# A change to a kernel

A Trainium2 kernel in raw Bass. Each change is traced through the code before it is run; then its result is given, and at the end why.

## The inputs

From the reference program:

~~~python
D_MODEL = 1024
BATCH = 1
SEQ = 256
DEPTH = 2
CHUNK = 64
GLA_HEADS = 4
GLA_DK = 64
GLA_DV = 128
GLA_RANK = 16
GLA_TAU = 16.0
RET_HEADS = 4
RET_DK = 128
RET_DV = 128
ROPE_BASE = 10000.0
D_FF = 2816
N_EXPERTS = 8
TOP_K = 2
D_FF_EXPERT = 1408
EPS = 1e-6
GLA_QK = GLA_HEADS * GLA_DK
GLA_V = GLA_HEADS * GLA_DV
RET_QK = RET_HEADS * RET_DK
RET_V = RET_HEADS * RET_DV
MIX_WIDTH = GLA_V + RET_V
IN_SPLITS = (GLA_QK, GLA_QK, GLA_V, GLA_V, GLA_RANK, RET_QK, RET_QK, RET_V, RET_V)
IN_WIDTH = sum(IN_SPLITS)
N_DENSE = (DEPTH + 1) // 2
N_MOE = DEPTH // 2
F32 = jnp.float32
CTX_LEN = 256
GRID_W = 64
MLA_HEADS = 8
QK_NOPE_DIM = 64
QK_ROPE_DIM = 32
QK_HEAD_DIM = QK_NOPE_DIM + QK_ROPE_DIM
V_HEAD_DIM = 64
Q_LORA_RANK = 256
KV_LORA_RANK = 128
MLA_OUT = MLA_HEADS * V_HEAD_DIM
CONV_DIM = 512
CONV_K = 3
D_IN = Q_LORA_RANK + KV_LORA_RANK + QK_ROPE_DIM + 3 * CONV_DIM
KV_COL_START = Q_LORA_RANK
KV_COL_END = Q_LORA_RANK + KV_LORA_RANK + QK_ROPE_DIM
N_MOD = 9
def setup_inputs(seed=0):
    out = dict(first_inputs(seed))
    for name, value in second_inputs(seed + 1).items():
        if name != "x":
            out[name + "_2"] = value
    return out
def setup_inputs(seed=0):
    import zlib
    import numpy as np
    out = dict(_drawn_inputs(seed))
    spreads = {}
    factors = {'norm_mix_g': 3.209,
     'norm_ffn_g': 2.944,
     'gla_b_alpha': 4.683,
     'gla_norm_g': 8.0,
     'ret_gn_g': 4.386,
     'ret_gn_b': 4.281,
     'ctx_2': 3.833,
     'b_ada_2': 3.21,
     'q_norm_w_2': 8.0,
     'kv_norm_w_2': 8.0}
    for name, (base, spread) in spreads.items():
        noise = np.random.default_rng([zlib.crc32(name.encode()), seed]).standard_normal(out[name].shape)
        drawn = base * np.exp(spread * noise) if base else spread * noise
        out[name] = __import__('jax').numpy.asarray(drawn.astype(out[name].dtype))
    for name, factor in factors.items():
        out[name] = (out[name] * factor).astype(out[name].dtype)
    return out
~~~

## The kernel

This version passes the check below. Parts that the changes do not touch are left out, as marked.

~~~python
import math
from contextlib import ExitStack
import numpy as np
import concourse.bass as bass
from concourse import mybir
F32 = mybir.dt.float32
F32R = mybir.dt.float32r
I32 = mybir.dt.int32
U32 = mybir.dt.uint32
ALU = mybir.AluOpType
ACT = mybir.ActivationFunctionType
AX = mybir.AxisListType
P = 128
D = 1024
KT = D // P
SEQ = 256
# ... lines 17 to 29 left out
EXPERTS = 8
# ... lines 31 to 40 left out
MOE = "ffn1.1"
# ... lines 42 to 55 left out
for _n, _w in TABLES:
# ... lines 57 to 60 left out
def route_tables():
    s = np.arange(P)
    first = np.broadcast_to(SEQ * np.arange(EXPERTS)[None, :], (P, EXPERTS))
# ... lines 64 to 105 left out
COL = {}
_at = 0
for _n, _w in VECTORS:
    COL[_n] = _at
    _at += _w
N_COLS = _at
PACKS = -(-N_COLS // P)
def program(nc, a, out):
    ctx = ExitStack()
    with ctx:
# ... lines 116 to 125 left out
        X, _ = at("residual", 4096, [P, KT, 512])
# ... lines 127 to 129 left out
        RAW, _ = at("weights_raw", 3 * 2816, [P, 3, 2816])
        WS, ws_at = at("weights_split", 6 * FFN_GROUP, [P, 3, 2, FFN_GROUP], F32R)
        AH, ah_at = at("ada_halves", 3 * 1024, [P, 2, 4, 3 * P])
        AROW, _ = at("ada_rows", 384, [P, 3 * P])
        TAB, _ = at("tables", TABLE_W, [P, TABLE_W])
        MX, mx_at = at("mix_extra", 2048, [P, 2048])
        SUMS = [[at(f"ada_sums{i}{s}", 384, [P, 3 * P], F32, mx_at + 768 * i + 384 * s)[0] for s in range(2)] for i in range(2)]
        COLS, _ = at("vector_columns", PACKS * P, [P, PACKS * P])
        MOD1, _ = at("mod_first", 96, [P, 96])
        MOD2, _ = at("mod_second", 288, [P, 144, 2])
        COND1, _ = at("cond_first", 8, [P, KT])
        COND2, _ = at("cond_second", 16, [P, KT, 2])
        TRIG, trig_at = at("trig", 512, [P, 2, SEQ])
        CONDP1, _ = at("cond_first_padded", KT * 32, [P, KT, 32], F32, g_at + 2 * GT * 512 - 256)
        CONDP2, _ = at("cond_second_padded", KT * 32, [P, KT, 32], F32, trig_at)
        RS, _ = at("rstd", 512, [P, 512])
        AB, _ = at("norm_scale", 16, [P, KT, 2])
        HG, _ = at("half_gate", 16, [P, KT, 2])
        WAL, _ = at("w_alpha", 512, [16, DEPTH, 256])
        ROUT, _ = at("router_w", 64, [P, KT, EXPERTS])
        SMALL, _ = at("small", 96, [P, 96])
        IDX, _ = at("expert_index", 16, [P, 2, EXPERTS], U32)
        RANK_EXPERT, _ = at("rank_expert", EXPERTS, [P, EXPERTS], I32)
        BLOCKS, _ = at("block_tables", EXPERTS + MOE_BLOCKS, [P, EXPERTS + MOE_BLOCKS])
        PACK, _ = at("vector_rows", 512, [P, PACKS, P], F32, mx_at)
        AF = [at(f"ada_first{i}", KT * D, [P, KT, D], F32, w)[0] for i, w in enumerate((hn_at, g_at))]
        TOKX, _ = at("token_rows", 2048, [P, 2, D], F32, g_at + KT * D)
        TOKC, _ = at("context_rows", 2048, [P, 2, D], F32, g_at + 4096)
        ROWF = [at(f"first_rows{i}", 512, [P, 512], F32, w)[0] for i, w in enumerate((trig_at, mx_at + 1280))]
        POSI, _ = at("positions", 256, [1, SEQ], I32, mx_at + 512)
        POSF, _ = at("positions_float", 256, [1, SEQ], F32, mx_at + 768)
        ANG, _ = at("angles", 768, [P, 3, SEQ], F32, mx_at + 1024)
        QT, _ = at("gla_q", 512, [P, 2, SEQ], F32, g_at)
        KG, _ = at("gla_k", 512, [P, 2, SEQ], F32, g_at + 512)
        VG, _ = at("gla_v", 1024, [P, 2, 512], F32, g_at + 1024)
        RG_G, _ = at("gla_gate", 1024, [P, 4, SEQ], F32, g_at + 2048)
        RQ, _ = at("ret_q", 1024, [P, 4, SEQ], F32, g_at + 3072)
        RK, _ = at("ret_k", 1024, [P, 4, SEQ], F32, g_at + 4096)
        RV, _ = at("ret_v", 1024, [P, 2, 512], F32, g_at + 5120)
        RG_R, _ = at("ret_gate", 1024, [P, 4, SEQ], F32, g_at + 6144)
        GA, _ = at("gla_rank", 256, [16, SEQ], F32, g_at + 7168)
        GD, _ = at("gla_decay", 3584, [P, 7, 512], F32, g_at + 7424)
        QF, _ = at("gla_products", 2048, [P, 4, 512], F32, hn_at + 2048)
        KD, _ = at("gla_key_decayed", 1024, [P, 2, 512], F32, hn_at + 6144)
        SG, _ = at("gla_state", 768, [P, 3, 2, P], F32, hn_at + 7168)
        SC, _ = at("gla_scores", 1024, [P, 8, P], F32, mx_at)
        KR, _ = at("ret_key_rows", 1024, [P, 2, 4, P], F32, mx_at + 1024)
        QD, _ = at("ret_q_decayed", 1024, [P, 4, SEQ], F32, g_at)
        SR, _ = at("ret_scores", 1024, [P, 2, 4, P], F32, g_at + 6144)
        OG, _ = at("gla_out", 1024, [P, 4, SEQ], F32, g_at + 8448)
        OR, _ = at("ret_out", 1024, [P, 4, SEQ], F32, g_at + 9472)
        SR2 = [at(f"ret_state{i}", 512, [P, 4, P], F32, g_at + w)[0] for i, w in enumerate((2048, 2560, 10496))]
        MIXG, _ = at("gla_split", 2048, [P, 2, 4, SEQ], F32R, g_at)
        MIXR, _ = at("ret_split", 2048, [P, 2, 4, SEQ], F32R, g_at + 3072)
        SQO, _ = at("out_squares", 1024, [P, 1024], F32, ring_at)
        RTO, _ = at("out_rstd", 1024, [P, 8, P], F32, ring_at + 1024)
        HROW = [at(f"token_rows_split{i}", 2048, [P, 2, D], F32R, hn_at + 2048 + 4096 * i)[0] for i in range(2)]
        XB = [at(f"block_split{i}", 2048, [P, 2, KT, P], F32R, hn_at + 4096 * i)[0] for i in range(2)]
        W2R, _ = at("expert_down", W2_PAIRS * 2 * D, [P, W2_PAIRS, 2, D], F32, g_at)
        HID, _ = at("block_hidden", FFN_GROUP, [P, FFN_GROUP], F32, g_at + W2_PAIRS * 2 * D)
        HIDT, _ = at("block_hidden_turned", FFN_GROUP, [P, GT, P], F32, g_at + W2_PAIRS * 2 * D + FFN_GROUP)
        RTAB, _ = at("route_tables", 2 * P, [P, 2 * P], F32, trig_at + 256)
        YS, _ = at("block_out_split", 2048, [P, 2, D], F32R, ring_at)
        ROUTE, _ = at("routing", 512, [P, 512], F32, mx_at)
        GATES, _ = at("expert_gates", 768, [P, MOE_DENSE, SEQ], F32, mx_at + 512)
        GATE_DIAG, _ = at("gate_diagonals", 768, [P, MOE_DENSE, 2, P], F32, mx_at + 1280)
        PICK, _ = at("block_pick", 512, [P, 2, 2 * P], F32R, mx_at)
        SQUARES, _ = at("end_squares", 4096, [P, 2, KT, SEQ], F32, hn_at)
        END_DIAG, _ = at("end_diagonal", 256, [P, SEQ], F32, mx_at + 1280)
        PLACE = [at(f"block_place{i}", 256, [P, SEQ], F32R, mx_at + 512 + 256 * i)[0] for i in range(2)]
        SLOT_ROWS, _ = at("slot_rows", 512, [P, 2, SEQ], F32, mx_at + 1280)
        FIRST, _ = at("first_choice_place", 256, [P, SEQ], F32, mx_at + 1792)
# ... lines 202 to 204 left out
        CQ, _ = at("latents", 1536, [P, 3, 512], F32, g_at + 6160)
        CNQ, _ = at("q_latent_split", 2048, [P, 2, 2, 512], F32R, ring_at)
        CNK, _ = at("kv_latent_split", 1024, [P, 2, 512], F32R, g_at + 10240)
        KPE, _ = at("rope_key", 512, [QK, 512], F32, mx_at)
        CY, _ = at("conv_out", 1024, [P, 2, 512], F32, mx_at + 512)
        CV = [CY[:, 0, :], CY[:, 1, :], GC[0][:, :], GC[1][:, :]]
        RS2, _ = at("rstd_kv", 512, [P, 512], F32, mx_at + 1536)
        QH, _ = at("mla_q", 4096, [QK, 8, 512], F32, g_at)
        KH, _ = at("mla_k", 4096, [QK, 8, 512], F32, g_at + 4096)
        VH, _ = at("mla_v", 2048, [P, 4, 512], F32, g_at + 8192)
        PR, _ = at("mla_probs", 2048, [P, 4, 512], F32, ring_at)
        PT = [at(f"mla_probs_t{i}", 1024, [P, 2, 4, P], F32, w)[0] for i, w in enumerate((mx_at + 512, g_at + 10240))]
        DG, _ = at("mla_sum_diagonals", 512, [P, 4, P], F32, mx_at)
        XT, _ = at("final_rows", 2048, [P, 2, D], F32, g_at)
        XF, _ = at("final_columns", 2048, [P, KT, SEQ], F32, g_at + 2048)
        PS = [ctx.enter_context(nc.psum_tensor(f"bank{i}", [P, 512], F32)) for i in range(8)]
# ... lines 221 to 232 left out
        ada_used = sem("ada_used")
        ada_copied = sem("ada_copied")
        cond_padded = sem("cond_padded")
        ada_done = sem("ada_done")
# ... lines 237 to 242 left out
        mod_ready = sem("mod_ready")
# ... lines 244 to 257 left out
        vector_steps = sem("vector_steps")
# ... lines 259 to 283 left out
        S = stage
# ... lines 285 to 289 left out
        def load(w, c0, n, kts, cuts, k0=0):
# ... lines 291 to 313 left out
        for layer in range(DEPTH):
# ... lines 315 to 335 left out
        for layer in range(DEPTH):
# ... lines 337 to 352 left out
            phase(f"ffnb.{layer}")
            loop_blocks(2)
        last_unit = {}
        for i, u in enumerate(units):
            last_unit[u[0]] = i
        def ffn_weights(name):
            i = int(name[-1])
            if name == "ffn1.0":
                gate, upw, dn = a["ffn_w1"][0], a["ffn_w3"][0], a["ffn_w2"][0]
            else:
                x = "1" if name.startswith("ffna") else "2"
                both = a[f"w_ffn{x}_in_2"][i]
# ... lines 365 to 388 stand in the diff
                return g * (2 * self.per) + (2 * (self.chunks + c) + h + 1)
            def done(self, g, c):
# ... lines 391 to 403 stand in the diff
            b, ks, cs, kts, cols = units[v]
            return raw_block(b % 3, kts, cols)[:, ks, cs]
# ... lines 406 to 413 left out
        def mod1(layer, chunk, k):
            return MOD1[:, layer * 48 + chunk * 8 + k:layer * 48 + chunk * 8 + k + 1]
        def mod2(layer, chunk, k, s):
            return MOD2[:, layer * 72 + chunk * 8 + k, s:s + 1]
        def tab(name, rows=P):
            c, w = TABLE_AT[name]
            return TAB[0:rows, c:c + w]
        def col(name, i=0, n=1, rows=P):
            return COLS[0:rows, COL[name] + i:COL[name] + i + n]
        ORDER = []
        for layer in range(DEPTH):
            ORDER += [f"in1.{layer}", f"out1.{layer}", f"ffn1.{layer}"]
        for layer in range(DEPTH):
# ... lines 427 to 429 left out
        for name in ORDER:
# ... lines 431 to 433 left out
            elif name in FFN:
                turns, T, _ = FFN[name]
# ... lines 436 to 461 left out
        for name in ["start"] + ORDER:
            turns = FFN[name][0] if name in FFN and name != MOE else 1
# ... lines 464 to 488 left out
        def _(sp):
# ... lines 490 to 494 left out
            def load_block(n):
                w, c0, cols, kts, k0 = blocks[n]
# ... lines 497 to 509 left out
            def load_ffn(name):
                turns = FFN[name][0]
                u0, n0 = PH[name]
                gate, up, down = ffn_weights(name)
# ... lines 514 to 525 left out
            def load_experts():
# ... lines 527 to 529 left out
                for g in range(MOE_DENSE):
                    e = ranked(g)
                    gate, up = (a[w][0][e].rearrange("(k p) n -> p k n", p=P) for w in ("moe_w1", "moe_w3"))
# ... lines 533 to 608 left out
        def _(pe):
# ... lines 610 to 668 left out
            def norm(stage, T):
                ready, added, seg, turns = SQ[stage]
# ... lines 671 to 673 left out
                pe.wait_ge(square_added, added + 6 * turns)
                for t in range(tiles):
                    mm(PS[6][:, 0:tiles], RS[:, t * P:(t + 1) * P], pick(t), start=t == 0, stop=False)
                for s in range(seg):
                    pe.wait_ge(square_ready, ready + 7 * turns + s + 1)
# ... lines 679 to 683 left out
                mm(PS[5][:, 0:T], tab("ones"), RS[:, 0:T], start=True, stop=True).then_inc(rstd_spread, 1)
# ... lines 685 to 699 left out
            def ffn(name):
                turns, T, n_ada = FFN[name]
# ... lines 702 to 707 left out
                for g in range(turns):
                    for p in range(30):
# ... lines 710 to 724 left out
                        if n_ada:
                            ada_sums(g, ADA[name], p)
            def ada_sums(g, x, p):
                for c in range(x.per):
                    if p == x.sum_at[4 * c + 3] + 2:
                        if c == 0:
# ... lines 731 to 739 stand in the diff
                x, x0 = ADA[MOE], XU[MOE] + MOE_DENSE * KT
                def ada_rows(n, h):
                    pe.wait_ge(ada_half[h], 16 * (x.chunks + n + 1))
# ... lines 743 to 745 left out
                def ada_turned(n):
                    pe.wait_ge(ada_copied, x.copied + n + 1)
                    pe.wait_ge(mod_ready, x.mods + n)
# ... lines 749 to 798 left out
                def turn(b):
                    for c, (c0, cn) in enumerate(UP_CHUNKS):
                        pe.wait_ge(S["moe_hidden"], 3 * b + c + 1)
                        if c == 0 and b == 0:
                            pe.wait_ge(mod_ready, x.mods + x.n_turns)
# ... lines 804 to 840 left out
                def dense(g):
                    dr, gh = DR[MOE], GH_AT[MOE]
                    n1, n2 = 1 + 2 * g, 2 + 2 * g
                    for p in range(30):
# ... lines 845 to 874 left out
                        if g == 0 and p == 10:
                            pe.wait_ge(S["moe_routed"], DIAGONAL)
                            mm(PS[4][:, 0:SEQ], tab("ones"), RS[:, 0:SEQ], start=True, stop=True)
                            mm(PS[4][:, SEQ:512], tab("ones"), FIRST[:, :], start=True, stop=True).then_inc(S["moe_products"], 1)
                        if g == MOE_DENSE - 1 and p == 25:
                            pe.wait_ge(mod_ready, x.mods + n2 + 1)
# ... lines 881 to 914 left out
            def out1(name, layer):
# ... lines 916 to 923 left out
                pe.wait_ge(split_both, u0 + 2)
                for k in order:
# ... lines 926 to 936 stand in the diff
                for m in range(KT):
                    pe.wait_ge(x_updated, XU[name] + seg * (m - 1))
                    unit(u0 + m, (u0 + m) % 3, PS[2 + m % 2][:, 0:T], (hn(0, T), hn(1, T)))
# ... lines 940 to 945 left out
            mm(PS[1][:, 0:SEQ], tab("ones")[0:1, :], POSF[:, :], start=True, stop=True).then_inc(S["positions_spread"], 1)
# ... lines 947 to 955 left out
            for layer in range(DEPTH):
# ... lines 957 to 999 left out
                def outputs(ready, place, scores, values, query, state, signal):
                    pe.wait_ge(*ready)
                    for h in range(HEADS):
                        for t in range(2):
                            b, c0 = PS[place(h)[0]], place(h)[1] + t * P
# ... lines 1005 to 1021 left out
                def sums(ready, place, signal):
# ... lines 1023 to 1075 left out
                for i in range(29):
# ... lines 1077 to 1094 left out
                        unit(u, slot, ps[:, 0:T], (hn(0, T), hn(1, T)))
                    if layer == 0:
                        in_modulation(i)
                    if layer == 0 and i == 3:
                        pe.wait_ge(tokens_loaded, 32)
# ... lines 1100 to 1105 stand in the diff
                norm(f"out1.{layer}", T)
                if layer == 0:
                    wait_h()
                    ffn("ffn1.0")
            def two_norms():
# ... lines 1111 to 1114 left out
                for j, (tile, c, ready) in enumerate(parts):
# ... lines 1116 to 1120 left out
                mm(PS[4][:, 0:SEQ], tab("ones"), END_DIAG[:, :], start=True, stop=True).then_inc(rstd_spread, 1)
                pe.wait_ge(diagonal_ready, n + 2)
                mm(PS[5][:, :], tab("ones"), RS[:, :], start=True, stop=True).then_inc(rstd_spread, 1)
# ... lines 1124 to 1126 left out
            for layer in range(DEPTH):
# ... lines 1128 to 1145 left out
                def latent_spread():
                    pe.wait_ge(S["latent_diagonal"], 2 * (layer + 1))
                    mm(PS[5][:, 0:Tq], tab("ones"), RS[:, 0:Tq], start=True, stop=True)
                    mm(PS[6][:, :], tab("ones"), RS2[:, :], start=True, stop=True).then_inc(S["latent_spread"], 1)
# ... lines 1150 to 1221 left out
                pairs, done = att_pairs(layer), att_first(layer)
                first, per = 2 * done, len(pairs) // 4
# ... lines 1224 to 1269 left out
        def _(act):
            steps = [0]
# ... lines 1272 to 1330 left out
            def ffn(name):
                turns, T, n_ada = FFN[name]
# ... lines 1333 to 1362 left out
            def ada_parts(g, x, p):
                for q, at_unit in enumerate(x.load_at):
                    c, h = q // 2, q % 2
                    if p == at_unit:
                        act.wait_ge(ada_used, x.halves(g, c, h))
                        act.dma_start(AH[:, h, :, :], x.view[g][c, h]).then_inc(ada_half[h], 16)
            def experts():
# ... lines 1370 to 1440 left out
                for b in range(MOE_BLOCKS):
# ... lines 1442 to 1446 left out
                    for c, (c0, cn) in enumerate(UP_CHUNKS):
                        act.activation(HID[:, c0:c0 + cn], PS[c][:, 0:cn], ACT.Silu).then_inc(S["moe_silu"], 1)
# ... lines 1449 to 1471 left out
                for k in range(KT):
                    act.wait_ge(x_updated, x0 + KT * (MOE_BLOCKS - 1) + k + 1)
                    act.activation(SQUARES[:, 0, k, :], X[:, k, 0:SEQ], ACT.Square).then_inc(S["end_squares"], 1)
                    act.activation(SQUARES[:, 1, k, :], X[:, k, 0:SEQ], ACT.Square, scale=col("final_g", k))\
                        .then_inc(S["end_squares"], 1)
            def out_phase(name):
                u0, u1 = PH[name][0], ends[name][0]
                seg = SQ[name][2]
                for u in range(u0, u1):
                    ahead(u, u1 + (0 if name == "out1.1" else 2))
# ... lines 1482 to 1487 stand in the diff
            act.wait_ge(turned_out_cols, 1)
            act.activation(COND1[:, :], col("c", 0, KT), ACT.Silu).then_inc(S["cond_made"], 1)
            act.activation(COND2[:, :, 0], col("c_2", 0, KT), ACT.Silu).then_inc(S["cond_made"], 1)
            act.activation(COND2[:, :, 1], col("c_ctx_2", 0, KT), ACT.Silu).then_inc(S["cond_made"], 1)
            for layer in range(DEPTH):
# ... lines 1493 to 1501 left out
                if layer == 0:
                    for n in range(4):
                        act.wait_ge(first_rows, n + 1)
                        if n >= 2:
                            act.wait_ge(ada_done, n - 1)
                        act.activation(ROWF[n % 2][:, :], PS[(7, 0)[n % 2]][:, :], ACT.Copy).then_inc(first_copied, 1)
                    for h in range(2):
                        act.wait_ge(ada_used, h + 1)
                        act.dma_start(AH[:, h, :, :], in_view[0, h]).then_inc(ada_half[h], 16)
# ... lines 1511 to 1515 left out
                def gate_log():
                    act.wait_ge(S["gate_abs"], layer + 1)
                    link(act.activation(GD[:, 6, :], GD[:, 5, :], ACT.Exp, scale=-1.0))
                    act.activation(GD[:, 6, :], GD[:, 6, :], ACT.Ln, bias=tab("ones")[:, 0:1]).then_inc(S["gate_log"], 1)
# ... lines 1520 to 1545 left out
                def gla_copy():
                    for h in range(HEADS):
                        c = (h // 2) * SEQ
                        x = act.activation(OG[:, h, :], PS[2 + h % 2][:, c:c + SEQ], ACT.Copy, scale=col("gla_norm_g", 4 * layer + h))
                    x.then_inc(S["gla_copied"], 1)
                    roots((S["gla_sums"], layer + 1), 448, 32, S["gla_roots"])
                def roots(ready, place, at_col, signal):
                    act.wait_ge(*ready)
                    act.activation(SMALL[:, at_col:at_col + 8], PS[4][:, place:place + 8], ACT.Sqrt, bias=tab("eps"),
# ... lines 1555 to 1557 left out
                    act.activation(MIXR[:, 0, :, :], OR[:, :, :], ACT.Copy).then_inc(S["ret_high"], 1)
                def trig():
                    if layer == 0:
# ... lines 1561 to 1566 stand in the diff
                for i in range(29):
                    ahead(u0 + i, 10 ** 9)
                    if layer == 0 and 5 <= i <= 12:
# ... lines 1570 to 1576 left out
                    if layer == 0 and 0 <= c < IN_CHUNKS:
                        act.wait_ge(ada_used, 2 * c + h + 3)
                        if c + 1 < IN_CHUNKS:
                            act.dma_start(AH[:, h, :, :], in_view[c + 1, h]).then_inc(ada_half[h], 16)
                        if h == 1:
                            act.wait_ge(ada_done, 4 + c)
                            act.activation(AROW[:, :], PS[4][:, 0:ADA_COLS], ACT.Copy).then_inc(ada_copied, 1)
# ... lines 1584 to 1592 left out
                        what = ((RG_R, RG_G)[i >= U_GG][:, (i - U_RG) % 4, :], ps[:, 0:SEQ], ACT.Silu)
                    if what:
                        act.wait_ge(unit_done, u0 + i + 1)
# ... lines 1596 to 1601 stand in the diff
                out_phase(f"out1.{layer}")
                root(T)
                if layer == 0:
                    norm_high(T, ab, lambda k, s: mod1(0, 3, k))
                    ffn("ffn1.0")
# ... lines 1607 to 1614 left out
            for layer in range(DEPTH):
# ... lines 1616 to 1680 left out
                pairs, done = att_pairs(layer), att_first(layer)
                first, per = 2 * done, len(pairs) // 4
                for n in range(len(pairs) + 2):
# ... lines 1684 to 1704 left out
                    if n >= 2 and (n - 1) % per == 0:
                        j = (n - 1) // per - 1
                        act.wait_ge(S["att_done"], done + n - 1)
# ... lines 1708 to 1718 left out
        def _(pool):
            pool.sem_inc(ada_used, 2)
        @blk.vector
        def _(dve):
            tt, ts, stt = dve.tensor_tensor, dve.tensor_scalar, dve.scalar_tensor_tensor
            steps = [0]
            def link(i):
                i.then_inc(vector_steps, 1)
                steps[0] += 1
                dve.wait_ge(vector_steps, steps[0])
# ... lines 1729 to 1746 left out
            def add_square(m, T, ready, added):
# ... lines 1748 to 1750 left out
                tt(RS[:, 0:T], RS[:, 0:T], square_tile(m, T), ALU.add).then_inc(square_added, 1)
# ... lines 1752 to 1772 left out
            def norm_final(dst, gain, signal, stage=None):
                dve.wait_ge(rstd_spread, norms[0])
                for k in range(KT + 1):
                    if k < KT:
                        stt(dst[:, k, 0:SEQ], X[:, k, 0:SEQ], gain(k), PS[5][:, 0:SEQ], ALU.mult, ALU.mult).then_inc(signal, 1)
                    m = k - 2
                    if stage and m >= 1:
                        add_square(m, SEQ, SQ[stage][0] + m + 1, SQ[stage][1] + m - 1)
            def residual(m, s, ps, gate, prev=None):
                if prev is not None:
# ... lines 1783 to 1807 stand in the diff
                seg = T // 256
                dr, gh, x0 = DR[name], GH_AT[name], XU[name]
                last = name == "ffnb.1"
                ahead(u0 - 1, u0 + 2)
                def turn(g, more):
                    for p in range(30):
# ... lines 1814 to 1826 left out
                        if p >= 2 * GT:
# ... lines 1828 to 1832 left out
                            for s in range(seg):
                                residual(m, s, src[:, s * 256:s * 256 + 256], gate(m, s),
                                         g * (8 * seg) + (x0 + m * seg + s - KT * seg + 1))
                        if n_ada:
                            for q, at_unit in enumerate(ADA[name].sum_at):
                                if p == at_unit:
                                    sum_quarter(g, ADA[name], q)
                        if n_ada and p == 29:
# ... lines 1841 to 1848 stand in the diff
                                   PS[4][:, 0:2 * n_ada].rearrange("p (a b) -> p a b", b=2),
                                   bias.unsqueeze(2).broadcast_to([P, n_ada, 2]), ALU.add).then_inc(mod_ready, 1)
                for g in range(turns):
# ... lines 1852 to 1858 stand in the diff
            def experts(gate, prepare):
                x, x0 = ADA[MOE], XU[MOE] + MOE_DENSE * KT
                r = lambda c, n, t=1: ROUTE[:, c:c + n * t].rearrange("p (t n) -> p t n", t=t) if t > 1 else ROUTE[:, c:c + n]
# ... lines 1862 to 1879 left out
                def place(b):
# ... lines 1881 to 1884 left out
                    stt(PLACE[b % 2][:, :], SLOT_ROWS[:, 1, :], row, FIRST[:, :], ALU.is_equal, ALU.add).then_inc(S["moe_placed"], 1)
# ... lines 1886 to 1898 left out
                def add_modulation(n):
                    dve.wait_ge(ada_done, x.done(n, 0))
                    bias = COLS[:, COL["b_ada_2"] + ADA_TILES * n:COL["b_ada_2"] + ADA_TILES * (n + 1)]
                    tt(MOD2[:, ADA_TILES * n:ADA_TILES * (n + 1), :], PS[6][:, 0:2 * ADA_TILES].rearrange("p (a b) -> p a b", b=2),
                       spread(bias, ADA_TILES, 2), ALU.add).then_inc(mod_ready, 1)
# ... lines 1904 to 1924 left out
                tt(r(80, 8, 2), choice[:, 0:2, :], choice[:, 2:4, :], ALU.add).then_inc(S["moe_routed"], 1)
# ... lines 1926 to 1934 left out
                ts(RANK_EXPERT[:, :], r(216, 8), EXPERTS - 1.0, None, ALU.min).then_inc(S["moe_routed"], 1)
# ... lines 1936 to 2007 left out
                for b in range(MOE_BLOCKS):
# ... lines 2009 to 2012 left out
                    for c, (c0, cn) in enumerate(UP_CHUNKS):
                        dve.wait_ge(S["moe_silu"], 3 * b + c + 1)
                        dve.wait_ge(*((S["moe_up_part"], 2 * b + c + 1) if c < 2 else (unit_done, EXP_U + UP_UNITS * (b + 1))))
                        tt(HID[:, c0:c0 + cn], HID[:, c0:c0 + cn], PS[3 + c][:, 0:cn], ALU.mult).then_inc(S["moe_hidden"], 1)
# ... lines 2017 to 2032 left out
                    if b + 1 == MOE_BLOCKS:
                        next_split[0] = PH["ffna.0"][0]
                        ahead(PH["ffna.0"][0] - 1, PH["ffna.0"][0] + 2)
                        prepare()
                    for h in range(2):
                        dve.wait_ge(S["moe_y_high"], 2 * b + h + 1)
                        c = slice(h * 512, (h + 1) * 512)
                        stt(YS[:, 1, c], PS[4 + h][:, :], SLOT_GATE[:, b % 4:b % 4 + 1], YS[:, 0, c].bitcast(F32),
                            ALU.mult, ALU.subtract).then_inc(S["moe_y_split"], 1)
                b = MOE_BLOCKS - 1
                for k in range(KT):
# ... lines 2044 to 2050 stand in the diff
                    ahead(u, u1 + (0 if name == "out1.1" else 2))
                    m = u - u0
                    if m >= 2:
                        add_square(m - 1, T, SQ[name][0] + m, SQ[name][1] + m - 2)
# ... lines 2055 to 2060 stand in the diff
            dve.wait_ge(S["first_turned"], 1)
            dve.tensor_copy(COLS[:, 0:N_COLS], PS[0][:, 0:N_COLS]).then_inc(turned_out_cols, 1)
            def pad_cond(dst, src, n):
                link(dve.memset(dst[:, :, :], 0.0))
                dve.tensor_copy(dst[:, :, 0:n], src).then_inc(cond_padded, 1)
            def token_columns(banks, at_token, done):
                for b in range(4):
                    dve.wait_ge(turned, done + b + 1)
# ... lines 2069 to 2076 left out
            ts(ANG[:, 0, :], PS[1][:, 0:SEQ], tab("inv_freq"), None, ALU.mult).then_inc(vector_steps, 1)
            steps[0] += 1
            norm_rstd(SEQ)
            dve.wait_ge(ada_done, 4)
            tt(MOD1[:, 0:16], PS[4][:, ADA_COLS:ADA_COLS + 16], col("ada_b", 0, 16), ALU.add).then_inc(mod_ready, 1)
            dve.wait_ge(mod_ready, 1)
# ... lines 2083 to 2100 left out
            for layer in range(DEPTH):
                T = SEQ
                mod = lambda chunk, k=None, layer=layer: (
# ... lines 2104 to 2115 left out
                def gate_abs():
# ... lines 2117 to 2122 left out
                    stt(GD[:, 5, :], GD[:, 4, :], -1.0, GD[:, 4, :], ALU.mult, ALU.max).then_inc(S["gate_abs"], 1)
# ... lines 2124 to 2131 left out
                def gla_products():
# ... lines 2133 to 2137 left out
                    stt(QF[:, 0, :], q, s, GD[:, 0, :], ALU.mult, ALU.mult).then_inc(S["gla_products"], 1)
                    tt(QF[:, 1, :], k, GD[:, 1, :], ALU.mult).then_inc(S["gla_products"], 1)
                    stt(QF[:, 2, :], q, s, GD[:, 1, :], ALU.mult, ALU.mult).then_inc(S["gla_products"], 1)
# ... lines 2141 to 2218 left out
                def ret_centre():
                    dve.wait_ge(S["ret_means"], layer + 1)
                    for j in range(2):
                        o = OR[:, 2 * j:2 * j + 2, :].rearrange("p a b -> p (a b)")
                        stt(o, PS[5 + j][:, :], -1.0 / P, o, ALU.mult, ALU.add).then_inc(S["ret_centred"], 1)
# ... lines 2224 to 2237 left out
                def rope(x, bank, turned_, signal):
# ... lines 2239 to 2244 left out
                    tt(x[:, :, :], x[:, :, :], OR[:, :, :], ALU.add).then_inc(signal, 1)
# ... lines 2246 to 2252 left out
                for i in range(29):
# ... lines 2254 to 2266 left out
                    if dst is not None:
                        dve.wait_ge(unit_done, u0 + i + 1)
                        src = ps[0:16, 0:SEQ] if i == U_GA else ps[:, 0:SEQ]
# ... lines 2270 to 2275 stand in the diff
                        token_columns((2, 3, 6, 7), SEQ, 4)
                    if layer == 0 and 7 <= i <= 13:
                        k = i - 6
# ... lines 2279 to 2281 left out
                        tt(RS[:, SEQ:512], RS[:, SEQ:512], RING[:, k % 2, 0:SEQ], ALU.add).then_inc(context_added, 1)
                if layer == 0:
                    dve.wait_ge(ada_done, 4 + IN_CHUNKS)
                    tt(MOD1[:, 16:48], PS[4][:, ADA_COLS + 16:ADA_COLS + 48], col("ada_b", 16, 32), ALU.add)\
# ... lines 2286 to 2292 stand in the diff
                    norm_apply(T)
                    ffn("ffn1.0", lambda m, s: mod(5, m))
            def columns(chunk, seg, half, layer):
                i = layer * 72 + chunk * 8
                for s in range(seg):
                    scale_columns(MOD2[:, i + 8:i + 16, s], col("norm_w_2", layer * 24 + (chunk // 3) * 8, 8), s)
                    if half:
                        link(ts(HG[:, :, s], MOD2[:, i + 16:i + 24, s], 0.5, None, ALU.mult))
            def prepare():
                dve.wait_ge(mod_ready, ADA[MOE].mods + ADA[MOE].n_turns)
                columns(0, 2, True, 0)
            def two_rstds():
# ... lines 2305 to 2318 left out
                for k in range(KT):
                    stt(X[:, k, 0:SEQ], X[:, k, 0:SEQ], col("final_g", k), PS[4][:, 0:SEQ], ALU.mult, ALU.mult).then_inc(x_updated, 1)
                dve.wait_ge(x_updated, XU["ffna.0"])
            experts(lambda m: mod1(1, 5, m), prepare)
            two_rstds()
            for layer in range(DEPTH):
                T = 512
                Tq = 512 if layer == 0 else SEQ
                def mod(chunk, k, s, layer=layer):
                    i = layer * 72 + chunk * 8 + k
                    return MOD2[:, i, s:s + 1]
# ... lines 2330 to 2358 left out
                for i in range(10):
# ... lines 2360 to 2366 left out
                    if i == 5:
# ... lines 2368 to 2371 left out
                        tt(KPE[r, 0:SEQ], KPE[r, 0:SEQ], CY[r, 0, 0:SEQ], ALU.add).then_inc(S["key_rope_made"], 1)
# ... lines 2373 to 2429 left out
                pairs, done = att_pairs(layer), att_first(layer)
                first, per = 2 * done, len(pairs) // 4
# ... lines 2432 to 2481 left out
~~~

## The check

Each version is built for the chip and then run in the instruction-level simulator with its race detector on. The run must end, and the outputs must be finite and agree with the reference within bounds. A version can fail by a data race, a semaphore race, a deadlock, NaN or inf, wrong values, a read of memory that it has not written, or a refusal by the build. The simulator fills memory that was never written with NaN and refuses most reads of bytes that still belong to an earlier tile. The race detector takes semaphore waits and drains, with what follows from them, as order. Queue order serves between TensorE's matmuls and transposes, except in the row-tile case below; on another engine it does not order a compute instruction's write after an earlier compute instruction's read, whatever the distance. It also counts as data races, when nothing orders them, two engines on one PSUM bank and 32-partition quadrant, reads included; two matmuls from different row tiles of one tiling mode into one bank and quadrant; and two Pool instructions in which different Q7 cores both read or both write the same 16 partitions, the cores being counted from each operand's start partition. A wait on an engine's compute instruction covers its earlier compute instructions. Most reads of SBUF or PSUM bytes last written under another tensor's name are refused, padding included.

## Change 1, to the kernel above

~~~diff
--- before.py
+++ after.py
@@ -365,24 +365,30 @@
                 gate, upw, dn = both[:, 0:D_FF], both[:, D_FF:2 * D_FF], a[f"w_ffn{x}_out_2"][i]
             up = lambda w: w.rearrange("(k p) (g n) -> g p k n", p=P, n=FFN_GROUP)
             return up(gate), up(upw), dn.rearrange("(g k p) n -> g p k n", p=P, k=GT)
-        FFN = {"ffn1.0": (2, 256, 24), "ffn1.1": (EXPERTS, 256, 3), "ffna.0": (2, 512, 24), "ffnb.0": (2, 512, 12),
+        FFN = {"ffn1.0": (2, 256, 12), "ffn1.1": (EXPERTS, 256, 3), "ffna.0": (2, 512, 24), "ffnb.0": (2, 512, 12),
                "ffna.1": (2, 512, 24), "ffnb.1": (2, 256, 0)}
         ADA_TILES = 3
         ADA_COLS = ADA_TILES * P
         IN_CHUNKS = 11
         class AdaTurns:
             def __init__(self, name, chunks, tiles, mods, first):
-                self.name, (turns, T, self.n) = name, FFN[name]
-                self.conds = 1 if name == "ffn1.0" else 2
+                turns, _, self.n = FFN[name] if name in FFN else (1, SEQ, 24)
+                self.name, self.conds = name, 1 if name in ("ffn1.0", "in1.1") else 2
                 self.chunks, self.tiles, self.mods, self.first = chunks, tiles, mods, first
                 self.per, self.n_turns = self.n // ADA_TILES, turns
                 self.copied = IN_CHUNKS
                 self.sum_at = [2 + 25 * q // (4 * self.per) for q in range(4 * self.per)]
                 self.load_at = [0 if q < 2 else self.sum_at[2 * q - 3] + 1 for q in range(2 * self.per)]
-                self.steps = 8 * self.conds - 2
-                w, c0 = (a["ada_w"][1], 0) if name == "ffn1.0" else (a["w_ada_2"][first // 72], first % 72 * P)
+                self.first_block, self.sums = self.conds == 1, SUMS
+                if name == "in1.1":
+                    self.sums = [[RAW[:, i, 2048:2048 + ADA_COLS]] for i in range(2)]
+                    self.sum_at = [2 + q + (q >= 20) for q in range(4 * self.per)]
+                    self.load_at = [0 if q < 2 else self.sum_at[2 * q - 3] + 1 for q in range(2 * self.per)]
+                w, c0 = (a["ada_w"][1], 24 * P * (name == "in1.1")) if self.first_block else (a["w_ada_2"][first // 72], first % 72 * P)
                 self.view = w[:, c0:c0 + turns * self.n * P].rearrange(
                     "(h k p) (g c n) -> g c h p k n", p=P, k=4, g=turns, n=ADA_COLS)
+            def conds_of(self, g, c):
+                return self.conds
             def chunk(self, g, c):
                 return g * self.per + (self.chunks + c)
             def halves(self, g, c, h):
@@ -391,13 +397,12 @@
                 return g * self.per + (4 + self.chunks + c + 1)
         in_view = a["ada_w"][0][:, 15 * P:48 * P].rearrange("(h k p) (c n) -> c h p k n", p=P, k=4, n=ADA_COLS)
         ADA, _chunks, _tiles, _mods, _first = {}, IN_CHUNKS, 48, 2, 0
-        for _n, (_turns, _t, _per) in FFN.items():
-            if _per:
-                x = ADA[_n] = AdaTurns(_n, _chunks, _tiles, _mods, _first)
-                _chunks += _turns * x.per
-                _tiles += _turns * _per
-                _mods += _turns
-                _first += 0 if _n == "ffn1.0" else _turns * _per
+        for _n in ("ffn1.0", "in1.1", "ffn1.1", "ffna.0", "ffnb.0", "ffna.1"):
+            x = ADA[_n] = AdaTurns(_n, _chunks, _tiles, _mods, _first)
+            _chunks += x.n_turns * x.per
+            _tiles += x.n_turns * x.n
+            _mods += x.n_turns
+            _first += 0 if x.first_block else x.n_turns * x.n
         def raw_block(s, kts, n):
             return RAW[:, s, 0:kts * n].rearrange("p (k n) -> p k n", k=kts)
         def unit_raw(v):
@@ -731,9 +736,9 @@
                             pe.wait_ge(mod_ready, g + x.mods)
                         pe.wait_ge(ada_used, x.halves(g, c, 1) + 2)
                         for t in range(ADA_TILES):
-                            for s in range(x.conds):
+                            for s in range(x.conds_of(g, c)):
                                 at_col = x.conds * (ADA_TILES * c + t) + s
-                                i = mm(PS[4][:, at_col:at_col + 1], SUMS[c % 2][s][:, t * P:(t + 1) * P], tab("ones")[:, 0:1],
+                                i = mm(PS[4][:, at_col:at_col + 1], x.sums[c % 2][s][:, t * P:(t + 1) * P], tab("ones")[:, 0:1],
                                        start=True, stop=True)
                         i.then_inc(ada_done, 1)
             def experts():
@@ -926,11 +931,16 @@
                     pe.wait_ge(S["mixed"], 5 * layer + (1 if k >= 4 else k + 2))
                     for m in (0, 1):
                         products(m, k)
+                if layer:
+                    ada_sums(0, ADA["in1.1"], 29)
+                    ada_sums(0, ADA["in1.1"], 30)
                 for m in range(2, KT):
                     pe.wait_ge(x_updated, XU[name] + m - 1)
                     pe.wait_ge(split_both, u0 + m + 1)
                     for k in order:
                         products(m, k)
+                    if layer:
+                        ada_sums(0, ADA["in1.1"], 29 + m)
             def out_phase(name, T):
                 u0, _ = PH[name]
                 seg = T // 256
@@ -1100,6 +1110,8 @@
                         turn_tokens(TOKC, (2, 3, 6, 7))
                     if i in extra:
                         extra[i]()
+                    if layer:
+                        ada_sums(0, ADA["in1.1"], i)
                 posted(27)
                 posted(28)
                 out1(f"out1.{layer}", layer)
@@ -1482,6 +1494,8 @@
                     m = u - u0 - 1
                     if m >= 0:
                         square(m, 256 * seg, XU[name] + seg * (m + 1))
+                    if name == "out1.1":
+                        ada_parts(0, ADA["in1.1"], 30 + m)
                 table(ACT.Sqrt)
                 last_square(name, XU[name] + seg * KT)
             act.wait_ge(S["first_turned"], 1)
@@ -1561,6 +1575,8 @@
                         act.wait_ge(S["angles_made"], 1)
                         for i in range(2):
                             act.activation(TRIG[:, i, :], ANG[:, 1 + i, :], ACT.Sin).then_inc(trig_ready, 1)
+                if layer:
+                    ada_parts(0, ADA["in1.1"], 0)
                 extra = {5: gate_log, 7: decay_exp, 10: gla_keys, 11: trig, 17: ret_keys, 20: ret_copy, 22: ret_squares,
                          23: lambda: roots((S["ret_sums"], layer + 1), 440, 16, S["ret_roots"]), 25: gla_squares,
                          26: gla_copy, 27: ret_split}
@@ -1596,6 +1612,8 @@
                         act.activation(*what).then_inc(drained[i % 2], 1)
                     if i in extra:
                         extra[i]()
+                    if layer and i:
+                        ada_parts(0, ADA["in1.1"], i)
                 for h in range(HEADS):
                     act.wait_ge(S["gla_weighted"], 4 * layer + h + 1)
                     act.activation(MIXG[:, 0, h, :], OG[:, h, :], ACT.Copy).then_inc(S["gla_high"], 1)
@@ -1783,25 +1801,32 @@
                     dve.wait_ge(x_updated, prev)
                 c = slice(s * 256, s * 256 + 256)
                 stt(X[:, m, c], ps, gate, X[:, m, c], ALU.mult, ALU.add).then_inc(x_updated, 1)
+            summed_at = [0, 0]
             def sum_quarter(g, x, q):
                 c, k0 = q // 4, q % 4 * 2
-                base = steps[0] + x.steps * c
-                def step(k, s):
-                    n = x.conds * k + s
-                    return g * (x.steps * x.per) + (base + n + 1 - (n >= 4 * x.conds))
+                conds = x.conds_of(g, c)
                 for k in (k0, k0 + 1):
                     if k % 4 == 0:
                         dve.wait_ge(ada_half[k // 4], g * (16 * x.per) + 16 * (x.chunks + c + 1))
                     if k == 0:
                         dve.wait_ge(ada_done, x.done(g, c - 2))
-                    for s in range(x.conds):
-                        w, cond = AH[:, k // 4, k % 4, :], COND1[:, k:k + 1] if x.conds == 1 else COND2[:, k, s:s + 1]
+                    for s in range(conds):
+                        w, cond = AH[:, k // 4, k % 4, :], (COND1[:, k:k + 1] if x.first_block else COND2[:, k, s:s + 1])
+                        out = x.sums[c % 2][s][:, :]
                         if k == 0:
-                            i = ts(SUMS[c % 2][s][:, :], w, cond, None, ALU.mult)
+                            i = ts(out, w, cond, None, ALU.mult)
                         else:
-                            dve.wait_ge(*((ada_used, x.halves(g, c, 0) + 2) if k == 4 and s == x.conds - 1 else (vector_steps, step(k - 1, s))))
-                            i = stt(SUMS[c % 2][s][:, :], w, cond, SUMS[c % 2][s][:, :], ALU.mult, ALU.add)
-                        i.then_inc(ada_used if k % 4 == 3 and s == x.conds - 1 else vector_steps, 1)
+                            if k == 4 and s == conds - 1:
+                                dve.wait_ge(ada_used, x.halves(g, c, 0) + 2)
+                            else:
+                                dve.wait_ge(vector_steps, summed_at[s])
+                            i = stt(out, w, cond, out, ALU.mult, ALU.add)
+                        if k % 4 == 3 and s == conds - 1:
+                            i.then_inc(ada_used, 1)
+                        else:
+                            i.then_inc(vector_steps, 1)
+                            steps[0] += 1
+                            summed_at[s] = steps[0]
             def ffn(name, gate):
                 turns, T, n_ada = FFN[name]
                 u0, n0 = PH[name]
@@ -1841,8 +1866,8 @@
                             x = ADA[name]
                             dve.wait_ge(ada_done, x.done(g, x.per - 1))
                             if name == "ffn1.0":
-                                tt(MOD1[:, bass.ds(g * 24 + 48, 24)], PS[4][:, 0:24],
-                                   COLS[:, bass.ds(g * 24 + (COL["ada_b"] + 48), 24)], ALU.add).then_inc(mod_ready, 1)
+                                tt(MOD1[:, g * n_ada + 48:(g + 1) * n_ada + 48], PS[4][:, 0:n_ada],
+                                   col("ada_b", 48 + g * n_ada, n_ada), ALU.add).then_inc(mod_ready, 1)
                             else:
                                 bias = COLS[:, bass.ds(g * n_ada + (COL["b_ada_2"] + x.first), n_ada)]
                                 tt(MOD2[:, bass.ds(g * n_ada + x.first, n_ada), :],
@@ -1852,7 +1877,6 @@
                     turn(g, not last or g + 1 < turns)
                 if n_ada:
                     dve.wait_ge(mod_ready, ADA[name].mods + turns)
-                    steps[0] += turns * ADA[name].steps * ADA[name].per
                 if not last:
                     next_split[0] = ends[name][0] + 2
                 dve.wait_ge(x_updated, x0 + turns * KT * seg)
@@ -2044,7 +2068,11 @@
                     dve.wait_ge(S["moe_scattered"], 4 * b + k // 2 + 1)
                     residual(k, 0, PS[(2, 3, 0, 1)[k // 2]][:, k % 2 * SEQ:(k % 2 + 1) * SEQ], gate(k), x0 + KT * (b - 1) + k + 1)
                 dve.wait_ge(x_updated, x0 + KT * MOE_BLOCKS)
-            def out_phase(name, T, gate):
+            def mixer_sums(i):
+                for q, at_unit in enumerate(ADA["in1.1"].sum_at):
+                    if i == at_unit:
+                        sum_quarter(0, ADA["in1.1"], q)
+            def out_phase(name, T, gate, between=None):
                 u0, u1 = PH[name][0], ends[name][0]
                 seg = T // 256
                 for u in range(u0, u1):
@@ -2055,6 +2083,8 @@
                     dve.wait_ge(unit_done, u + 1)
                     for s in range(seg):
                         residual(m, s, PS[(0 if name[:4] == "out1" else 2) + m % 2][:, s * 256:s * 256 + 256], gate(m, s))
+                    if between:
+                        between(m)
                 dve.wait_ge(x_updated, XU[name] + KT * seg)
             dve.wait_ge(start_loaded, 16 * (2 + PACKS))
             dve.tensor_copy(POSF[:, :], POSI[:, :]).then_inc(S["positions_float"], 1)
@@ -2270,6 +2300,8 @@
                         dve.tensor_copy(dst, src).then_inc(drained[i % 2], 1)
                     if i in extra:
                         extra[i]()
+                    if layer:
+                        mixer_sums(i)
                     if layer == 0 and i == 9:
                         angles()
                     if layer == 0 and i == 4:
@@ -2286,7 +2318,12 @@
                         .then_inc(mod_ready, 1)
                 gla_scale()
                 dve.wait_ge(mod_ready, 2)
-                out_phase(f"out1.{layer}", T, lambda m, s: mod(2, m))
+                out_phase(f"out1.{layer}", T, lambda m, s: mod(2, m), (lambda m: mixer_sums(29 + m)) if layer else None)
+                if layer:
+                    x = ADA["in1.1"]
+                    dve.wait_ge(ada_done, x.done(0, x.per - 1))
+                    tt(MOD1[:, 72:96], PS[4][:, 0:24], col("ada_b", 72, 24), ALU.add).then_inc(mod_ready, 1)
+                    dve.wait_ge(mod_ready, x.mods + 1)
                 scale_columns(mod(4), col("norm_ffn_g", 8 * layer, 8), 0)
                 norm_rstd(T)
                 if layer == 0:
~~~

### Trace

1. The hunks, in order.
- Line 365: `ffn1.0` goes from 24 to 12 tiles a turn (per 4). New `in1.1`: one turn, n 24, per 8, conds 1, sums in `RAW[:, i, 2048:2432]`, own `sum_at` and `load_at`, `ada_w[1]` columns 3072 to 6144.
- Line 391: ADA order becomes ffn1.0, in1.1, ffn1.1 and the rest.
- Line 731: `ada_sums` reads `x.sums`, writes `PS[4]` (columns 0 to 23 for `in1.1`), increments `ada_done`.
- Lines 926 and 1100: TensorE calls `ada_sums` in `in1.1` (p = i) and `out1.1` (29, 30, then 29+m).
- Lines 1482, 1561, 1596: ScalarE calls `ada_parts` (loads `AH`, `ada_half`, waits `ada_used`).
- Line 1783: `sum_quarter` counts `vector_steps` directly.
- Lines 1841, 1852: `MOD1` slices of 12; the bulk `steps[0] +=` goes.
- Lines 2044 to 2286: VectorE calls `mixer_sums`, then adds `PS[4][:, 0:24]` into `MOD1[:, 72:96]`.

2. Counts. ffn1.0 has chunks 11, mods 2, and 2 × 4 = 8 chunks. in1.1 has chunks 19, mods 4, 8 chunks. ffn1.1 starts at chunks 27, as before (11 + 16), with mods 5 in place of 4. `mod_ready`: 2 before ffn1.0, 4 after its turns, 5 after the new add. `dve.wait_ge(mod_ready, x.mods + 1)` is 5, and the printed later waits use `x.mods`. Columns: ffn1.0 covers 0 to 2 × 12 × 128 = 3072 and writes `MOD1` 48:60 and 60:72; in1.1 covers 3072 to 6144 and writes 72:96. Chunks 3, 4, 5 of layer 1 are `MOD1` 72:96, and `mod(4)` is read after the wait on 5. The counts agree.

3. ffn1.0 at per 4. `sum_at` = 2 + 25q // 16 gives 2, 3, 5, 6, 8, ..., 25. TensorE runs at `sum_at[4c+3] + 2` = 8, 14, 21, 27, all under 30. For `vector_steps` with conds 1: k = 0, 1, 2 increment, k = 3 increments `ada_used`, k = 4 waits on `ada_used` at `halves + 2`, k = 5 waits on the step of k = 4. That is six increments a chunk, equal to the old `8 * 1 - 2`. With conds 2, k = 4, s = 0 waits on the step of k = 3, s = 0, which was counted. `for g in range(turns)` is a Python loop, so `summed_at` holds plain numbers and the removed bulk addition is replaced exactly.

4. in1.1 schedule. `sum_at[q]` = 2 + q below 20, 3 + q from 20: 2 to 21, then 23 to 34. VectorE gets i = 0 to 28, then 29 + m = 29 to 36. TensorE needs p = 7, 11, 15, 19, 23, 28, 32, 36; i reaches 28 and 29 + m gives 31 to 36. `load_at` for q ≥ 2: 4, 6, ..., 22, 25, 27, 29, 31.

5. Does ScalarE reach p = 29 and 31? The unit loop gives 1 to 28. `out_phase` has `m = u - u0 - 1`, so 30 + m runs from 29 to 36 over eight units. Both loads are issued.

6. Is there a cycle? Load q = 14 (c 7, h 0) at u0 waits `ada_used` at halves(7, 0) = 53, the release of chunk 6 half 0. That is VectorE q = 25 at i = 28, which needs load q = 12 at p = 25. Load q = 15 at u0 + 2 waits on chunk 6 half 1, VectorE q = 27 at m = 1. It needs `unit_done` u0 + 2 and load q = 13, not this load. VectorE q = 28 at m = 2 waits `ada_done` for chunk 5, done by TensorE at i = 28. TensorE chunk 6 at m = 3 waits for VectorE m = 1, chunk 7 at m = 7 for VectorE m = 5. Each wait points backward in the printed lines.

7. `RAW[:, i, 2048:2432]`. `RAW` is three slots of 2816. `raw_block` uses `0:kts * n`. The block widths of `in1.1` and `out1.1` are in left-out lines, so whether a block passes 2048 cannot be read. The name is the same tensor, and k = 0 writes before any read. Earlier use of these bytes belongs to ffn1.0, whose slots could fill 2816; its split readers are left out. The next such loads are the experts, and the ordering lines in `load_experts` are left out. No fault is shown here, and none is excluded.

8. `PS[4]` in the mixer. TensorE now writes `PS[4][:, at_col]` on 128 partitions, all four quadrants, after units 7, 11, 15, 19, 23, 28. Other users of this bank in the same phase: `roots` has `act.activation(SMALL[...], PS[4][:, place:place + 8], ACT.Sqrt, ...)`, called at i = 23 with place 440 after `S["ret_sums"]`, and at i = 26 in `gla_copy` with place 448 after `S["gla_sums"]`. The columns are disjoint from 0:24. The Trainium skill, "PSUM — Partial Sum Buffer", states that two engines on one bank and quadrant collide even at different addresses, and the check counts it so. Each pair needs a semaphore path.

9. Chunk 4, TensorE p = 23, against the ScalarE read at place 440. The read waits only on `S["ret_sums"]`. The ScalarE extras place `ret_squares` at 22 and the roots at 23, so the sums matmul falls in TensorE's iteration 22 or 23; the TensorE `extra` table is left out. In either case `extra[i]()` stands before `ada_sums(0, ADA["in1.1"], i)`, so the p = 23 matmuls are issued after the `ret_sums` increment. That increment does not cover them.

10. Is the write ordered after the read? The only wait before these matmuls is `pe.wait_ge(ada_used, x.halves(g, c, 1) + 2)`, met by VectorE q = 19 at i = 21. VectorE at i = 21 has no printed wait on `ret_roots`, and ScalarE's roots come two iterations later. TensorE unit 23 would wait on a `drained` count of unit 21, which ScalarE signals before `extra[23]`. If the sums stand in iteration 23, only this `ada_used` wait lies between them and the new matmuls. If they stand in 22, the waits of unit 23 are on earlier work. The gap in `sum_at` at i = 22 delays only q ≥ 20, so chunk 4 stays at 23. The write to columns 12 to 14 and the read of 440:448 have no printed order.

11. Chunk 5, p = 28, against the read at 448 (ScalarE i = 26). TensorE waits for VectorE q = 23 at i = 26, and unit 28 for the drain of unit 26, signalled before `extra[26]`. A path through `gla_roots` is not printed. This is a second candidate, met later.

12. The add into `MOD1[:, 72:96]`. It follows `ada_done` at done(0, 7), after the last `PS[4]` write. Bits cleared by other `start=True` matmuls leave the data. Next on TensorE is `norm`, on `PS[6]` and `PS[5]`. The write before chunk 0 is guarded by `pe.wait_ge(mod_ready, g + x.mods)` = 4. This closes. One PSUM input on VectorE, fp32 throughout: legal operands.

13. Weighing. Counts, indices and wait chains close. The first open fault is the unordered pair on `PS[4]` in layer 1: TensorE's chunk 4 matmuls at i = 23 against ScalarE's `roots` read, which does not depend on timing since the detector goes by waits. The pair at i = 28 and the `RAW` tail rank below it. The forecast is a data race, with the reservation that the TensorE `extra` table is left out and could hold an ordering wait.

Verdict before the run: it fails with a data race (chance of passing: 30 in 100).

### Result

The version failed with a data race.

~~~text
PsumBankConflict: PSUM bank conflict (core 0): Activation READ(bank4) and the earlier PE WRITE(bank4) both use PSUM bank 4, partitions 0-31, and nothing orders them: the earlier instruction is PE instruction #3520 and engine Activation is only synchronized with PE instructions through #3517.
Prior Instruction I-5627 :  PE Matmult out=[dt.float32@bank4_set+14:[[512, 128], [1, 1]]] in=[dt.float32@tables_57_set+128:[[2367, 128], [1, 1]], dt.float32@weights_raw_53_set+2304:[[8448, 128], [1, 128]]] start_tensor_calc=True stop_tensor_calc=True tile_size=(128, 128) tile_position=(0, 0)  update:S[ada_done]++1
Current Instruction I-20580 : ACT Activation wait:S[ret_sums]>=2 out=[dt.float32@small_76_set+16:[[96, 128], [1, 8]]] in=[dt.float32@bank4_set+440:[[512, 128], [1, 8]], dt.float32@tables_57_set+2341:[[2367, 128], [1, 1]], 0.0078125, 0] func=ActivationFunctionType.Sqrt  update:S[ret_roots]++1
~~~

## Trying a fix

Steps 9 and 10 found it: PE #3520 is the last chunk 4 matmul (bank 4 column 14, `weights_raw` 2304 = 2048 + 256), while `ret_sums` covers only #3517. TensorE needs `ret_roots` before chunk 4 and, by step 11, `gla_roots` before chunk 5.

~~~diff
--- before.py
+++ after.py
@@ -1112,4 +1112,8 @@
                         extra[i]()
                     if layer:
+                        if i == 23:
+                            pe.wait_ge(S["ret_roots"], layer + 1)
+                        if i == 28:
+                            pe.wait_ge(S["gla_roots"], layer + 1)
                         ada_sums(0, ADA["in1.1"], i)
                 posted(27)
~~~

Each root read signals its semaphore once a layer, so a count of 2 puts both reads before the matmuls of chunks 4 and 5. ScalarE reaches roots 23 and 26 with units already issued, so no cycle shows, provided that the left-out TensorE extras issue `gla_sums` by unit 28. Another unprinted reader of bank 4, or the `RAW` tails against expert loads, could still fail. Passing is more likely than not. Chance of passing: 70 in 100.

The patched version passed the check.

The run confirms that the wait on `ret_roots` before chunk 4 cures the reported race; the patched version was not run on a chip. "TensorE needs … `gla_roots` before chunk 5" is not shown: that wait was not run alone, rests on left-out lines, and may add more order than needed. Chunk 4 could instead be issued ahead of the `ret_sums` increment.

## Why change 1 failed

The Trainium skill, "PSUM — Partial Sum Buffer", gives the rule: two engines on one bank and quadrant need a semaphore order, even at disjoint columns. Before the change no `ada_sums` call stood in layer 1's unit loop, so these three matmuls did not stand there; the modulation columns that they fill were computed in `ffn1.0`.

On a chip an overlap would raise `PSUM_COLLISION` and could return wrong values to the read (not run).

The trace in hindsight. Steps 9 and 10 decided it.

Step 9 rested on the left-out TensorE `extra` table; the matmul counts leave room for chunk 4's three matmuls only, so the sums likely stand in iteration 23. Steps 10 and 11 guessed which `drained` count a unit waits on. The patched version keeps the `RAW` tail, so step 7's doubt is settled for the check, by lines not printed. Its wait on `gla_roots` orders the pair of step 11, so whether that pair raced without it is left open.

To carry over. When new matmuls are put into spare columns of a PSUM bank that another engine reads or writes, check that each is issued before the TensorE compute instruction whose increment the other access waits on, or is ordered after that access by a wait, its own or an earlier one. Disjoint columns in one bank and quadrant give no protection.
